# A change to a kernel

A Trainium2 kernel in raw Bass. Each change is traced through the code before it is run; then its result is given, and at the end why.

## The inputs

From the reference program:

~~~python
D_MODEL = 1024
BATCH = 1
SEQ = 256
DEPTH = 2
GRID_W = 64
CTX_LEN = 256
EPS = 1e-6
CONV_DIM = 512
CONV_K = 31
MLSTM_HEADS = 4
MLSTM_DIM = 1024
MLSTM_HEAD_DIM = MLSTM_DIM // MLSTM_HEADS
MLSTM_CHUNK = 64
M_INIT = -1e30
ATTN_HEADS = 8
ATTN_KV_HEADS = 2
ATTN_GROUP = ATTN_HEADS // ATTN_KV_HEADS
ATTN_HEAD_DIM = 64
ATTN_DIM = ATTN_HEADS * ATTN_HEAD_DIM
KV_DIM = ATTN_KV_HEADS * ATTN_HEAD_DIM
Q_BLOCK = 128
ROPE_THETA = 10000.0
D_FF = 2816
FFN_CONV_K = 3
N_BRANCH = 3
IN_SIZES = (2 * CONV_DIM, 3 * MLSTM_DIM, MLSTM_DIM, 4 * MLSTM_HEADS, ATTN_DIM, KV_DIM, KV_DIM, N_BRANCH * D_MODEL)
N_IN = sum(IN_SIZES)
HEAD_DIM = 64
ROT_DIM = HEAD_DIM // 4
ROPE_THETA_2 = 500000.0
DIFF_HEADS = 4
DIFF_VDIM = 2 * HEAD_DIM
SB_HEADS = 8
MOBA_HEADS = 8
MOBA_BLOCK = 256
MOBA_TOPK = 3
MOBA_Q_CHUNK = 64
FFN_DIM = 2816
NORM_EPS = 1e-6
DIFF_QK_W = DIFF_HEADS * 2 * HEAD_DIM
DIFF_W = DIFF_HEADS * DIFF_VDIM
SB_W = SB_HEADS * HEAD_DIM
MOBA_W = MOBA_HEADS * HEAD_DIM
def setup_inputs(seed=0):
    out = dict(first_inputs(seed))
    for name, value in second_inputs(seed + 1).items():
        if name != "x":
            out[name + "_2"] = value
    return out
def setup_inputs(seed=0):
    import zlib
    import numpy as np
    out = dict(_drawn_inputs(seed))
    spreads = {}
    factors = {'norm1_w': 4.37,
     'norm2_w': 4.007,
     'branch_gate_b': 8.0,
     'conv_dw_b': 3.169,
     'conv_ln_w': 6.954,
     'conv_ln_b': 5.573,
     'mlstm_norm_w': 8.0,
     'q_norm_w': 8.0,
     'k_norm_w': 8.0,
     'ffn_conv_b': 3.202,
     'diff_norm_g_2': 16.924,
     'g_ffn1_pre_2': 11.202,
     'g_ffn1_post_2': 22.498,
     'g_mix_post_2': 12.475,
     'g_ffn2_pre_2': 15.287,
     'g_ffn2_post_2': 30.911,
     'lam_q1_2': 2.833,
     'g_mix_pre_2': 3.004}
    for name, (base, spread) in spreads.items():
        noise = np.random.default_rng([zlib.crc32(name.encode()), seed]).standard_normal(out[name].shape)
        drawn = base * np.exp(spread * noise) if base else spread * noise
        out[name] = jnp.asarray(drawn.astype(out[name].dtype))
    for name, factor in factors.items():
        out[name] = (out[name] * factor).astype(out[name].dtype)
    return out
~~~

## The kernel

This version passes the check below. Parts that the changes do not touch are left out, as marked.

~~~python
from contextlib import ExitStack
import numpy as np
import concourse.bass as bass
from concourse import mybir
F32 = mybir.dt.float32
ACT = mybir.ActivationFunctionType
ALU = mybir.AluOpType
AX = mybir.AxisListType
P = 128
D = 1024
KD = D // P
SEQ = 256
CTX = 256
NT = CTX + SEQ
X0 = CTX
# ... lines 16 to 26 left out
FF = 2816
FK = FF // P
# ... lines 29 to 49 left out
BANKS = 8
SUM_RING = 3
# ... lines 52 to 72 left out
    at, out = 0, {}
# ... lines 74 to 138 left out
        self.bank, self.n, self.per = bank, n, per
class Block:
    def __init__(self, slot, n, per, cols):
        self.slot, self.n, self.per, self.cols, self.after = slot, n, per, cols, None
# ... lines 143 to 145 left out
class Pair:
    def __init__(self, units, h, first):
        self.units, self.h, self.wide = units, h, h == 2 * P
        self.order = [1, 5, 2, 6, 3, 7, 4] if first else [1, 2, 7, 6, 5, 3, 4]
        if self.wide:
            two_six, one_seven, three_four, five = units
            self.at = {1: (one_seven, 0), 7: (one_seven, 1), 2: (two_six, 0), 6: (two_six, 1),
                       3: (three_four, 0), 4: (three_four, 1), 5: (five, 0)}
        else:
            y, x = units
            self.at = {1: (y, 0), 2: (y, 1), 6: (y, 2), 7: (y, 3), 5: (x, 0), 3: (x, 1), 4: (x, 2)}
        order = self.order
        self.opens = {p for i, p in enumerate(order) if all(self.at[o][0] is not self.at[p][0] for o in order[:i])}
        self.fills = {p for i, p in enumerate(order) if all(self.at[o][0] is not self.at[p][0] for o in order[i + 1:])}
    def unit(self, p):
        return self.at[p][0]
    def columns(self, p, n=1):
        a = self.at[p][1] * self.h
        return slice(a, a + n * self.h)
class Plan:
    def __init__(self):
        self.bank_uses, self.slot_uses = [0] * BANKS, [0] * RING
        self.bank_at = self.slot_at = 0
        self.units, self.blocks, self.weights, self.pairs, self.n_chunks = {}, {}, [], {}, 0
        self.per_bank, self.per_slot = [0] * BANKS, [0] * RING
    def take_units(self, name, n):
        out = []
        for _ in range(n):
            b = self.bank_at % BANKS
            out.append(Unit(b, self.bank_uses[b], self.per_bank))
            self.bank_uses[b] += 1
            self.bank_at += 1
        self.units.setdefault(name, []).extend(out)
        return out
    def take_at(self, name, b):
        self.units.setdefault(name, []).append(Unit(b, self.bank_uses[b], self.per_bank))
        self.bank_uses[b] += 1
    def filler2(self, i):
        name, first, g = filler_of(i)
        if g % 2 == 0:
            self.take_blocks(name, "v2" if name == "sv2" else "gt2", 1, SLOT, first)
        self.take_at(name, 6 + g % 2)
        self.blocks[name][-1].after = self.units[name][-1]
# ... lines 189 to 199 left out
        units, blocks = self.take_units(name, n_units), self.take_blocks(name, dram, n_blocks, cols, first)
        for b, block in enumerate(blocks):
            block.after = units[((b + 1) * n_units + n_blocks - 1) // n_blocks - 1]
    def paired_down(self, name, first_chunk):
        for p in range(KD // 2):
            units = self.pair(name, P)
            for c in range(3):
                block = self.take_blocks(name, name, 1, 4 * HALF_TILES[c] * P, 3 * p + c)[0]
                block.after = units[1] if c == 2 else Chunk(1, first_chunk + 2 * p + c)
    def pair(self, name, h, leads=True):
        units = self.take_units(name, 4 if h == 2 * P else 2)
        pairs = self.pairs.setdefault(name, [])
        pairs.append(Pair(units, h, leads and not pairs))
        return units
    def pair_in(self, name, h, j, leads=False):
        units = self.pair(name, h, leads)
# ... lines 216 to 238 left out
        units = self.pair(name, h, True)
        block.after = units[2] if h == 2 * P else units[1]
# ... lines 241 to 260 left out
    plan = Plan()
# ... lines 262 to 336 left out
        units, blocks = plan.take_units(f"pj{l}", KD), plan.take_blocks(f"pj{l}", f"pj{l}", 2, SLOT)
# ... lines 338 to 366 left out
    plan.before2 = (list(plan.bank_uses), list(plan.slot_uses))
    plan.bank_at += -plan.bank_at % BANKS
    plan.slot_at += -plan.slot_at % RING
    plan.per_bank, plan.per_slot = [0] * BANKS, [0] * RING
# ... lines 371 to 405 left out
        plan.per_bank[b] = plan.bank_uses[b] - plan.before2[0][b]
    for s in range(RING):
        plan.per_slot[s] = plan.slot_uses[s] - plan.before2[1][s]
    plan.weights1, plan.weights2 = plan.weights[:n_weights], plan.weights[n_weights:]
# ... lines 410 to 441 left out
    at, out = 0, []
# ... lines 443 to 446 left out
class Tally:
    def __init__(self):
        self.made, self.taken = {}, {}
    def sent(self, sem, n=1):
        self.made[sem.name] = self.made.get(sem.name, 0) + n
        return self.made[sem.name]
    def at(self, sem, n):
        return n
    def next(self, sem, n=1):
        self.taken[sem.name] = self.taken.get(sem.name, 0) + n
        return self.taken[sem.name]
def build(nc, dram, out, plan, weights):
    ctx = ExitStack()
    with ctx:
        def sb(name, cols):
            return ctx.enter_context(nc.sbuf_tensor(name, [P, cols], F32))
        def sem(name):
            return ctx.enter_context(nc.semaphore(name))
# ... lines 465 to 473 left out
        res, hn = cut(res_t, 0, KD, NT), cut(h_t, 0, KD, NT)
# ... lines 475 to 480 left out
        wsum = cut(mixer_t, 0, SUM_RING, 3, NT)
# ... lines 482 to 484 left out
        at = iter(range(0, 480))
# ... lines 486 to 499 left out
        mark = little(1)
# ... lines 501 to 503 left out
        ident, ones, bd = cst("ident", P), cst("ones", P), cst("bd", P)
        eps, one = cst("eps"), cst("one")
# ... lines 506 to 530 left out
        merged2, yb = cut(osig_t, 0, KD, SEQ), cut(osig_t, 2048, KD, SEQ)
# ... lines 532 to 569 left out
        hnorm2, sq2, rope_t = cut(turned_t, 0, KD, SEQ), cut(turned_t, 2048, KD, SEQ), cut(turned_t, 2048, 2, SEQ)
        swapped = [cut(region_b, 0, KD, SEQ), cut(region_b, 5120, KD, SEQ)]
        dsq = cut(region_b, 4864, 2, 2, SEQ)
        bank = [ctx.enter_context(nc.psum_tensor(f"bank{b}", [P, 512], F32)) for b in range(BANKS)]
        conditions_landed, inputs_landed = sem("conditions_landed"), sem("inputs_landed")
        parameters_landed, constants_landed = sem("parameters_landed"), sem("constants_landed")
        slot_landed = [sem(f"slot{s}_landed") for s in range(RING)]
        bank_full = [sem(f"bank{b}_full") for b in range(BANKS)]
        bank_free = [sem(f"bank{b}_free") for b in range(BANKS)]
        out_stored = sem("out_stored")
        act_step, dve_step = sem("act_step"), sem("dve_step")
        cc_cleared, silu_c, mod_ready, res_ready, sq_ready, post_sq = (sem(n) for n in (
            "cc_cleared", "silu_c", "mod_ready", "res_ready", "sq_ready", "post_sq"))
        sum_ready, rstd_ready, scaled, h_ready, h2_ready, gate_abs = (sem(n) for n in (
            "sum_ready", "rstd_ready", "scaled", "h_ready", "h2_ready", "gate_abs"))
        gate_ln, gate_am, v_room, warg_ready, w_exp, pw_ready = (sem(n) for n in (
            "gate_ln", "gate_am", "v_room", "warg_ready", "w_exp", "pw_ready"))
        hr_ready, hnorm_ready, asq_ready, ars_ready, ars_used, aqn_ready = (sem(n) for n in (
            "hr_ready", "hnorm_ready", "asq_ready", "ars_ready", "ars_used", "aqn_ready"))
        aqk_ready, amax_ready, aexp_ready, anorm_ready, zarg_ready, apt_ready = (sem(n) for n in (
            "aqk_ready", "amax_ready", "aexp_ready", "anorm_ready", "zarg_ready", "apt_ready"))
        conv_done, lnx_ready, lsq_ready, lnr_ready, lnz_ready = (sem(n) for n in (
            "conv_done", "lnx_ready", "lsq_ready", "lnr_ready", "lnz_ready"))
        conv_h, merged_ready, cv_mid, silu_ready, hid_ready, lam_prod = (sem(n) for n in (
            "conv_h", "merged_ready", "cv_mid", "silu_ready", "hid_ready", "lam_prod"))
        rope_ready, ob_ready = (sem(n) for n in (
            "rope_ready", "ob_ready"))
        sums_made, sums_used, one_copied, hid2_ready, turned_ready, mix_step, chunk_done = (sem(n) for n in (
            "sums_made", "sums_used", "one_copied", "hid2_ready", "turned_ready", "mix_step", "chunk_done"))
        gains_ready = sem("gains_ready")
        qk_pair, swap_landed = sem("qk_pair"), [sem(f"swap{i}_landed") for i in range(2)]
        pre_sq, pre_sum, mix_scaled, hnorm2_ready = sem("pre_sq"), sem("pre_sum"), sem("mix_scaled"), sem("hnorm2_ready")
        isums_made, isums_used, conv_gated, osig_ready, aq_copied = (sem(n) for n in (
# ... lines 603 to 608 stand in the diff
            per_layer = use.per[use.bank if isinstance(use, Unit) else use.slot]
            n = use.n
            if i.__class__ is not int or i:
# ... lines 612 to 615 left out
        def emptied(eng, u, l=0):
            eng.wait_ge(bank_free[u.bank], count(u, 0, l) + 1)
# ... lines 618 to 635 left out
        def _(sp):
            inputs = [(con[:, 0:NCON_FIRST], dram["con"][:, 0:NCON_FIRST]), (res[:, :, 0:CTX], dram["ctx"]),
                      (res[:, :, X0:NT], dram["x"])]
            def wait_done(b, i=0, i_step=0, l=0):
# ... lines 640 to 643 left out
                else:
                    sp.wait_ge(bank_full[b.after.bank], count(b.after, i, l, i_step) + 1)
# ... lines 646 to 713 left out
        def _(pe):
            T = Tally()
            def begin(u, i=0, l=0, step=1):
                n = count(u, i, l, step)
                if n.__class__ is not int or n > 0:
                    pe.wait_ge(bank_free[u.bank], n)
# ... lines 720 to 730 left out
            def gemm(name, src, c0, c1, l=0, ready=None, after=None):
                units, blocks = plan.units[name], plan.blocks[name]
                n_full = len(blocks) // RING
                def body(i, first, n):
                    for r in range(n):
                        b = blocks[first + r]
                        landed(b, i, l)
                        for m in range(2):
                            u = units[2 * (first + r) + m]
                            begin(u, i, l)
                            product(bank[u.bank][:, 0:c1 - c0], b, m * KD, src, c0, c1,
                                    ready=(lambda k: pe.wait_ge(ready, T.next(ready)))
                                    if ready is not None and first + r + m == 0 and i.__class__ is int else None
                                    ).then_inc(bank_full[u.bank], 1)
# ... lines 745 to 760 left out
            def column_sums(name, lhs, src_tiles, waits, l=0, midway=None):
                u = plan.units[name][0]
                begin(u, 0, l)
                n = src_tiles[0].shape[-1]
                for k, s in enumerate(src_tiles):
                    if midway and k == len(src_tiles) // 2:
                        midway()
                    for w in waits[k]:
                        pe.wait_ge(w, T.next(w))
                    mm = nc.tensor.matmul(bank[u.bank][:, 0:n], lhs, s, start=k == 0, stop=k == len(src_tiles) - 1)
                mm.then_inc(bank_full[u.bank], 1)
            def norm_sums(name, c0, l=0, midway=None):
                column_sums(name, ones, [hn[:, k, c0:NT] for k in range(KD)], [[sq_ready]] * KD, l, midway)
            def norm_sum(name, c0, l=0):
                column_sums(name, ones, [hn[:, 0, c0:NT]], [[sum_ready]], l)
# ... lines 776 to 781 left out
            def rows(l, c):
# ... lines 783 to 787 left out
                mm.then_inc(bank_full[u.bank], 1)
            def rows_half(l, c, half):
# ... lines 790 to 794 left out
                row_products(u, b, half).then_inc(bank_full[u.bank] if half else chunk1_done, 1)
            def columns(l, c):
# ... lines 797 to 799 left out
                nc.tensor.transpose(bank[u.bank][:, 0:P], mrow[:, ROW_PLACE[c], :], ident).then_inc(bank_full[u.bank], 1)
# ... lines 801 to 808 left out
            def value_tile(l, h, t):
# ... lines 810 to 817 left out
                mm.then_inc(bank_full[u.bank], 1)
            def mlstm(l, full):
# ... lines 820 to 824 left out
                def weights_of(h, d):
# ... lines 826 to 828 left out
                    for n, u in enumerate(plan.units[f"pv{l}.{h}.{d}"]):
# ... lines 830 to 835 left out
                        mm.then_inc(bank_full[u.bank], 1)
                def running_max(h, d):
# ... lines 838 to 840 left out
                    nc.tensor.matmul(bank[u.bank][:, 0:NT - c0], ident[:, row:row + 1].to_broadcast([P, P]),
                                     gA[:, c0:NT], start=True, stop=True).then_inc(bank_full[u.bank], 1)
                def turn_head(h):
                    pe.wait_ge(hnorm_ready, T.next(hnorm_ready))
                    for f, u in enumerate(plan.units[f"hT{l}.{h}"]):
# ... lines 846 to 849 left out
                        mm.then_inc(bank_full[u.bank], 1)
                for h in range(HEADS):
                    for j, u in enumerate(plan.units[f"qk{l}.{h}"]):
# ... lines 853 to 857 left out
                        mm.then_inc(bank_full[u.bank], 1)
# ... lines 859 to 874 left out
            def head_norms(l, full):
                def after(m):
                    if 1 <= m <= 5:
# ... lines 878 to 881 left out
                        nc.tensor.matmul(bank[u.bank][:, 0:SEQ], cst("rot1", P), qa[:, i, X0:NT], start=True, stop=True
                                         ).then_inc(bank_full[u.bank], 1)
                    if m < 5:
# ... lines 885 to 888 left out
                        nc.tensor.matmul(bank[u.bank][:, 0:NT - c0], bd, asq[:, m % 2, c0:NT], start=True, stop=True
                                         ).then_inc(bank_full[u.bank], 1)
                return after
            def attention1(l, last_head, c0):
                def gate_half(m, half):
# ... lines 894 to 900 left out
                    if half:
                        mm.then_inc(bank_full[u.bank], 1)
                pe.wait_ge(aqk_ready, T.next(aqk_ready, 5))
                jobs = attention_jobs(l)
                def scores(n):
# ... lines 906 to 908 left out
                    for z, u in enumerate(plan.units[f"as{l}.{n}"]):
                        nc.tensor.matmul(bank[u.bank][:, 0:keys],
                                         qa[z * DH:(z + 1) * DH, i, q0 + q * P:q0 + (q + 1) * P],
                                         qa[z * DH:(z + 1) * DH, 4, 0:keys], start=True, stop=True
                                         ).then_inc(bank_full[u.bank], 1)
                def turn(n):
                    _, keys, _, _ = jobs[n]
                    emptied(pe, plan.units[f"as{l}.{n}"][1])
                    for q, u in enumerate(plan.units[f"at{l}.{n}"]):
# ... lines 918 to 921 left out
                        mm.then_inc(bank_full[u.bank], 1)
                def values(n):
                    _, keys, _, _ = jobs[n]
                    u = plan.units[f"ao{l}.{n // 2}"][0]
                    begin(u)
# ... lines 927 to 931 left out
                    mm.then_inc(bank_full[u.bank], 1)
                for n in range(-2, len(jobs)):
# ... lines 934 to 937 left out
                    if n >= 0 and n % 2:
                        values(n)
                    for m, half in gate_parts(l, n):
# ... lines 941 to 947 stand in the diff
                    return lambda k: ring[:, s, i, k * P:(k + 1) * P]
                operands = {1: (quarter(0), act.b11, "b11"), 2: (quarter(1), act.b21, "b21"), 7: (quarter(2), act.t3, "t3"),
                            6: (summed(1), act.t2, "t2"), 5: (summed(0), act.t1, "t1"), 3: (summed(2), act.b22, "b22"),
                            4: (quarter(3), act.t4, "t4")}
                sums_before = {5: 1, 7: 2, 6: 3, 3: 4}
                waited = 0
                landed(b, 0, l)
                for x, p in enumerate(pair.order):
                    if midway and x == 4:
                        midway()
                    lhs, rhs, what = operands[p]
                    u = pair.unit(p)
                    if begins and p in pair.opens:
                        begin(u, 0, l)
                    if sums_before.get(p, 0) > waited:
                        pe.wait_ge(made, T.next(made, sums_before[p] - waited))
                        waited = sums_before[p]
                    for k in range(n):
                        act.wait(what, k)
                        mm = nc.tensor.matmul(bank[u.bank][:, pair.columns(p)], lhs(k), rhs(k),
                                              start=begins and p in pair.opens and k == 0,
                                              stop=ends and p in pair.fills and k == n - 1)
                    if ends and p in pair.fills:
# ... lines 971 to 976 stand in the diff
                    self.b11, self.b21 = (lambda k: src[:, k0 + k, c0:c0 + h]), (lambda k: src[:, k0 + n + k, c0:c0 + h])
                    self.t3 = t3 or (lambda k: src[:, k0 + k, c0 + h:c0 + 2 * h])
                    self.b22 = lambda k: src[:, k0 + n + k, c0 + h:c0 + 2 * h]
                    self.t1, self.t2, self.t4 = t1, t2, t4
                    self.wait = wait
            def in_pairs(l, c0):
# ... lines 983 to 987 left out
                def in_pair(name, j, x, midway=None):
                    pair = plan.pairs[name][j]
                    t1, t2, t4, t3 = in_turned(l, pair.wide)
                    act = Halves(hn, lambda k: t1[:, k, :], lambda k: t2[:, k, :], lambda k: t4[:, k, :], 0, KD // 2,
                                 0 if pair.wide else X0, pair.h, lead_wait if x == 0 else lambda what, k: None,
# ... lines 993 to 996 left out
            def merge1(l, c0, in_pair):
                h, w = (NT - c0) // 2, NT - c0
                for j in range(KD // 2):
# ... lines 1000 to 1005 left out
                    for m in (2 * j, 2 * j + 1):
                        u = plan.units[f"ap{l}"][m]
                        begin(u)
                        product(bank[u.bank][:, 0:w], b, 4 * (m % 4), oat, c0, NT, 4).then_inc(bank_full[u.bank], 1)
# ... lines 1010 to 1062 left out
            for l in range(DEPTH):
# ... lines 1064 to 1088 left out
                product(bank[uk.bank][:, 0:NT], b, 0, hn, 0, NT).then_inc(bank_full[uk.bank], 1)
# ... lines 1090 to 1094 left out
                mm.then_inc(bank_full[uv.bank], 1)
# ... lines 1096 to 1105 left out
                mm.then_inc(bank_full[u.bank], 1)
# ... lines 1107 to 1111 left out
                def place_gates():
# ... lines 1113 to 1115 left out
                    nc.tensor.matmul(bank[u.bank][:, :], cst("place", P), gbuf[:, 2, :], start=True, stop=True
                                     ).then_inc(bank_full[u.bank], 1)
# ... lines 1118 to 1140 left out
                for x, u in enumerate(plan.units[f"gateT{l}"]):
# ... lines 1142 to 1145 left out
                    mm.then_inc(bank_full[u.bank], 1)
                attention1(l, mlstm(l, full), c0)
                pe.wait_ge(conv_h, T.next(conv_h, CK))
                for m, u in enumerate(plan.units[f"pj{l}"]):
# ... lines 1150 to 1153 left out
                    product(bank[u.bank][:, 0:NT - c0], b, 4 * (m % 4), cacc, c0, NT, CK).then_inc(bank_full[u.bank], 1)
# ... lines 1155 to 1167 left out
            def ffn(f, l):
                base = (DEPTH + 2 * l + f - 1) * (FK + 3 * KD // 2) + 12 * (l + f - 1)
                for j, b in enumerate(plan.blocks[f"f{f}up"]):
                    act = Halves(hn, lambda k: hn[:, k, 0:P], lambda k: hn[:, 4 + k, 0:P], lambda k: hn[:, k, P:2 * P],
                                 0, KD // 2, X0, P, up_wait if j == 0 else lambda what, k: None)
                    seven(b, (base + j) % SUM_RING, plan.pairs[f"f{f}up"][j], KD // 2, act, sums_made, sums_used, True, True, l)
# ... lines 1174 to 1180 left out
                for q, b in enumerate(plan.blocks[f"f{f}dn"]):
                    p, c = divmod(q, 3)
                    n = HALF_TILES[c]
                    act = Halves(hid2, lambda k, c=c: hid2_t[0][:, 4 * c + k, :], lambda k, c=c: hid2_t[1][:, 4 * c + k, :],
# ... lines 1185 to 1194 stand in the diff
                begin(u, 0, l)
                pe.wait_ge(lam_prod, T.next(lam_prod))
                nc.tensor.matmul(bank[u.bank][:, 0:2], ones, lamp, start=True, stop=True).then_inc(bank_full[u.bank], 1)
                base = (DEPTH + 2 * l + 1) * (FK + 3 * KD // 2) + (l + 1) * 12 - 12
                for j, b in enumerate(plan.blocks["qk2"]):
                    act = Halves(hn, lambda k: hn[:, k, 0:P], lambda k: hn[:, 4 + k, 0:P], lambda k: hn[:, k, P:2 * P],
                                 0, KD // 2, X0, P, up_wait if j == 0 else lambda what, k: None, lambda k: hn[:, 4 + k, P:2 * P])
                    seven(b, (base + j) % SUM_RING, plan.pairs["qk2"][j], KD // 2, act, sums_made, sums_used, True, True, l)
# ... lines 1203 to 1206 left out
                def value_part(u, b, t, ks):
                    cols = tile(b, 0, 2 * KD).rearrange("p (m k c) -> p k m c", m=2, k=KD)
                    for k in ks:
                        mm = nc.tensor.matmul(bank[u.bank][:, 0:2 * P].rearrange("p (m c) -> p m c", m=2),
                                              hnorm2[:, k, t * P:(t + 1) * P], cols[:, k],
                                              start=k == 0, stop=k == KD - 1)
                    return mm
                for x, b in enumerate(plan.blocks["v2"]):
                    landed(b, 0, l)
                    for t in range(2):
                        u = plan.units["v2"][2 * x + t]
                        begin(u, 0, l)
                        value_part(u, b, t, range(KD)).then_inc(bank_full[u.bank], 1)
                def filler_half(i, half):
# ... lines 1221 to 1232 left out
                    if half:
                        mm.then_inc(bank_full[u.bank], 1)
# ... lines 1235 to 1239 left out
                def scores(n):
# ... lines 1241 to 1249 left out
                    for x, (ta, a, tb, b, o) in enumerate(parts):
                        for z, u in enumerate(units):
                            mm = nc.tensor.matmul(bank[u.bank][:, o], qk2[z * DH:(z + 1) * DH, ta, a],
                                                  qk2[z * DH:(z + 1) * DH, tb, b], start=True, stop=True)
                            if x:
                                mm.then_inc(bank_full[u.bank], 1)
                def turn(n):
# ... lines 1257 to 1269 left out
                    mm.then_inc(bank_full[u.bank], 1)
                def values(n):
# ... lines 1272 to 1292 left out
                    mm.then_inc(bank_full[u.bank], 1)
                for n in range(-2, 24):
# ... lines 1295 to 1302 left out
                    if n in DIFF_NORM_AT:
                        x = DIFF_NORM_AT.index(n)
                        u = plan.units["dnorm"][x]
                        begin(u, 0, l)
                        pe.wait_ge(asq_ready, T.next(asq_ready))
                        nc.tensor.matmul(bank[u.bank][:, :].rearrange("p (a c) -> p a c", a=2), ones, dsq[:, x],
                                         start=True, stop=True).then_inc(bank_full[u.bank], 1)
                for b in GATE_ORDER:
# ... lines 1311 to 1314 left out
                    for m, u in enumerate(plan.units[f"pj2.{b}"]):
                        x = plan.blocks[f"pj2.{b}"][m // 4]
                        if m % 4 == 0:
                            landed(x, 0, l)
                        begin(u, 0, l)
# ... lines 1320 to 1326 stand in the diff
        def _(act):
            A = Tally()
            a_ = nc.scalar.activation
# ... lines 1330 to 1335 left out
            def full_bank(u, i=0, l=0, step=1):
                act.wait_ge(bank_full[u.bank], count(u, i, l, step) + 1)
# ... lines 1338 to 1348 left out
            def squares(src, c0, wait, ready):
                for k in range(KD):
                    wait(k)
                    a_(hn[:, k, c0:NT], src(k), ACT.Square).then_inc(ready, 1)
# ... lines 1353 to 1373 left out
            def out_squares(l, c0, p):
                act.wait_ge(res0_ready, A.next(res0_ready))
                a_(hn[:, 2 * p:2 * p + 2, c0:NT], res[:, 2 * p:2 * p + 2, c0:NT], ACT.Square).then_inc(post_sq, 2)
                A.sent(post_sq, 2)
            def dn_squares(p):
                act.wait_ge(res1_ready, A.next(res1_ready))
                a_(hn[:, 2 * p:2 * p + 2, :], res[:, 2 * p:2 * p + 2, :], ACT.Square).then_inc(post_sq, 2)
                A.sent(post_sq, 2)
            def pre_gain(name, l, p):
                for k in (2 * p, 2 * p + 1):
                    a_(hn[:, k, X0:NT], res[:, k, X0:NT], ACT.Copy, scale=p2(l, name, k)).then_inc(h2_ready, 1)
            def pre_square(p):
                a_(sq2[:, 2 * p:2 * p + 2, :], res[:, 2 * p:2 * p + 2, X0:NT], ACT.Square).then_inc(pre_sq, 1)
# ... lines 1387 to 1465 left out
            def conv_norm(l, c0, n):
                if n == MEAN_AT + 1:
                    for m in range(CK):
                        act.wait_ge(lnx_ready, A.next(lnx_ready))
                        a_(lsq[:, m, c0:NT], cacc[:, m, c0:NT], ACT.Square).then_inc(lsq_ready, 1)
# ... lines 1471 to 1507 left out
            for l in range(DEPTH):
# ... lines 1509 to 1546 left out
                for j in range(KD // 2):
# ... lines 1548 to 1555 left out
                    if j == 0:
# ... lines 1557 to 1559 left out
                        a_(gbuf[:, 1, :], gbuf[:, 1, :], ACT.Ln, bias=one).then_inc(gate_ln, 1)
# ... lines 1561 to 1660 left out
            def layer2(l):
# ... lines 1662 to 1669 left out
                    first_pair()
                    rstd_of(plan.units[name][0], SEQ, D, rstd[:, X0:NT], rstd_ready, l)
                def post(name, raw):
# ... lines 1673 to 1680 stand in the diff
                    full_bank(y, 0, l)
                    if before is not None:
                        emptied(act, before, l)
# ... lines 1684 to 1694 left out
                    A.next(hid2_ready, 2)
                def post_pairs(name, raw, gain):
                    table(EXP_LN)
# ... lines 1698 to 1707 stand in the diff
                            a_(yb[:, m, :], yb[:, m, :], ACT.Copy, scale=hpost[:, gain + m:gain + m + 1])
                    rstd_of(plan.units[name][0], SEQ, D, rstd[:, X0:NT], rstd_ready, l)
                pre("f1pre", lambda: first_product(0, plan.units["f1up"][0], None))
# ... lines 1711 to 1734 left out
                def exps(n):
# ... lines 1736 to 1740 left out
                    else:
# ... lines 1742 to 1744 left out
                        a_(au2[:, n % 2, :], au2[:, n % 2, :], ACT.Ln, bias=one).then_inc(aexp_ready, 1)
# ... lines 1746 to 1786 left out
                post("mpost", "wo2")
# ... lines 1788 to 1792 left out
        def _(dve):
            V = Tally()
            v = nc.vector
            def full_bank(u, i=0, l=0, step=1):
                dve.wait_ge(bank_full[u.bank], count(u, i, l, step) + 1)
            def step(ins):
                ins.then_inc(dve_step, 1)
# ... lines 1800 to 1812 stand in the diff
            partial = [0]
            def own_residual():
                dve.wait_ge(res_ready, V.at(res_ready, V.made["res_ready"]))
            def norm1(l, c0, gain, after_half=None, modulate=None):
                dve.wait_ge(rstd_ready, V.next(rstd_ready))
                for k in range(KD):
# ... lines 1819 to 1822 left out
                    for half, (a, b) in enumerate(((0, CTX), (X0, NT))):
                        if a < c0:
                            continue
                        ins = v.scalar_tensor_tensor(hn[:, k, a:b], res[:, k, a:b], gain[:, k, 1 - half:2 - half],
# ... lines 1827 to 1862 left out
            def mlstm(l, full):
# ... lines 1864 to 1867 left out
                def weights_of(h, d):
# ... lines 1869 to 1881 left out
                    def weigh(x):
# ... lines 1883 to 1888 left out
                        else:
                            ins.then_inc(pw_ready, 1)
                            V.sent(pw_ready)
                            dve.wait_ge(pw_ready, V.at(pw_ready, V.made["pw_ready"]))
                            v.tensor_copy(mark, one).then_inc(bank_free[u.bank], 1)
# ... lines 1894 to 1954 left out
            def head_norm(l, full):
# ... lines 1956 to 1965 left out
                def turn(i):
# ... lines 1967 to 1973 left out
                    dve.wait_ge(ars_used, V.at(ars_used, V.made["ars_used"]))
                    v.tensor_tensor(xl, xl, atmp, ALU.add).then_inc(aqk_ready, 1)
                    V.sent(aqk_ready)
                    dve.wait_ge(aqk_ready, V.at(aqk_ready, V.made["aqk_ready"]))
# ... lines 1978 to 2014 left out
            def conv_norm(l, c0):
# ... lines 2016 to 2025 left out
                v.tensor_copy(mark, one).then_inc(bank_free[u.bank], 1)
# ... lines 2027 to 2034 left out
            def merge(l, c0, w, pairs, in_last):
# ... lines 2036 to 2107 left out
                dve.wait_ge(res0_ready, V.at(res0_ready, V.made["res0_ready"]))
            taps_made, tap_step = [0] * DEPTH, [0] * CK
            def conv_taps(l, c0, n):
                seg = slice(0, 2) if c0 == 0 else slice(1, 2)
# ... lines 2112 to 2137 left out
            FFN2 = FK + 3 * KD // 2 + 12
# ... lines 2139 to 2158 left out
            def halves1(src, k0, n, c0, h, sums_, made, each, part=0, t3=None):
# ... lines 2160 to 2167 left out
                if part in (0, 2):
                    if each:
                        dve.wait_ge(made, V.next(made, each))
                    dve.wait_ge(turned1_ready, V.made["turned1_ready"])
# ... lines 2172 to 2218 left out
            def mix_first(pair, dst, first):
                h, seg = pair.h, dst[:, 0:4 * pair.h].rearrange("p (s c) -> p s c", c=pair.h)
# ... lines 2221 to 2232 left out
                v.tensor_tensor(seg[:, 2], bank[u.bank][:, pair.columns(7)], seg[:, 1], ALU.add).then_inc(bank_free[u.bank], 1)
            def mix_last(pair, dst):
                h, seg = pair.h, dst[:, 0:4 * pair.h].rearrange("p (s c) -> p s c", c=pair.h)
# ... lines 2236 to 2247 left out
                v.tensor_tensor(seg[:, 1:3], bank[u.bank][:, pair.columns(3, 2)].rearrange("p (s c) -> p s c", c=h),
                                seg[:, 1:3], ALU.add).then_inc(bank_free[u.bank], 1)
            def first_modulation(l, half):
# ... lines 2251 to 2259 left out
                dve.wait_ge(mod_ready, V.at(mod_ready, V.made["mod_ready"]))
# ... lines 2261 to 2267 left out
            for l in range(DEPTH):
# ... lines 2269 to 2295 left out
                def conv_product(j):
                    dve.wait_ge(conv_gated, V.next(conv_gated))
                    x, seg = in_mix(l, conv_mix(l, j)), slice(0, 2) if full else slice(1, 2)
# ... lines 2299 to 2356 left out
                def segs(a):
# ... lines 2358 to 2431 left out
                dve.wait_ge(res1_ready, V.at(res1_ready, V.made["res1_ready"]))
            v.tensor_copy(mark, one).then_inc(res_ready, KD)
            V.made["res_ready"] = KD
            def layer2(l):
# ... lines 2436 to 2458 left out
                def sums(x):
                    if x == per_layer:
                        if l + 1 < DEPTH:
                            sums_of(l + 1, 0)
                    elif x == per_layer + 1:
                        if l + 1 < DEPTH:
                            sums_of(l + 1, 1)
                    else:
                        sums_of(l, x)
                def halves(src, k0, n, c0, t1, t2, t4, made, upto, part=0, t3=None):
                    b11, b12 = src[:, k0:k0 + n, c0:c0 + P], src[:, k0:k0 + n, c0 + P:c0 + 2 * P]
                    b21, b22 = src[:, k0 + n:k0 + 2 * n, c0:c0 + P], src[:, k0 + n:k0 + 2 * n, c0 + P:c0 + 2 * P]
                    dve.wait_ge(made, upto)
# ... lines 2472 to 2474 left out
                    if part in (0, 2):
                        dve.wait_ge(turned_ready, V.made["turned_ready"])
# ... lines 2477 to 2483 left out
                def mix_y(j, y, dst):
                    dve.wait_ge(one_copied, V.next(one_copied))
                    full_bank(y, 0, l)
                    seg = dst.rearrange("p (s c) -> p s c", c=P)
                    v.tensor_tensor(seg[:, 0:2], bank[y.bank][:, P:3 * P].rearrange("p (s c) -> p s c", c=P),
# ... lines 2489 to 2501 stand in the diff
                    name, base = f"f{f}dn", (f - 1) * FFN2 + FK
                    units = plan.units[name]
                    for p in range(KD // 2):
                        for c in range(3):
                            if 3 * p + c + 2 < 3 * KD // 2:
                                sums(base + 3 * p + c + 2)
                        if p:
                            mix_x(units[2 * p - 2], units[2 * p - 1], yb[:, 2 * p - 2:2 * p, :].rearrange("p a c -> p (a c)"))
                        if p == KD // 2 - 1:
                            sums(FK + 3 * KD // 2 if f == 1 else per_layer)
                            sums((FK + 3 * KD // 2 if f == 1 else per_layer) + 1)
                        mix_y(p, units[2 * p], yb[:, 2 * p:2 * p + 2, :].rearrange("p a c -> p (a c)"))
                        if p >= 2:
                            if p > 2:
                                own(partial[0])
                            dve.wait_ge(post_sq, V.next(post_sq, 2 if p == 2 else 1))
                            ins = v.tensor_tensor(hn[:, 0:2, X], hn[:, 0:2, X], hn[:, 2 * p - 2:2 * p, X], ALU.add)
                            if p < KD // 2 - 1:
# ... lines 2520 to 2532 stand in the diff
                    both = [P, 2, SEQ]
                    def add(k, scaled_at):
                        own(scaled_at)
                        v.tensor_tensor(res[:, k:k + 2, X], res[:, k:k + 2, X], yb[:, k:k + 2, :], ALU.add).then_inc(res_ready, 2)
                        V.sent(res_ready, 2)
                    for k in range(0, KD, 2):
                        last = step(v.tensor_tensor(yb[:, k:k + 2, :], yb[:, k:k + 2, :],
                                                    rstd[:, X].unsqueeze(1).to_broadcast(both), ALU.mult))
# ... lines 2541 to 2545 left out
                def up(name):
                    base = (int(name[1]) - 1) * FFN2
# ... lines 2548 to 2580 left out
                for j in range(12):
# ... lines 2582 to 2596 left out
                    if j < 8:
                        emptied(dve, units[2 * j + 1], l)
                        v.tensor_copy(mark, one).then_inc(qk_pair, 1)
# ... lines 2600 to 2604 left out
                for i in range(2):
                    dve.wait_ge(swap_landed[i], 16 * 6 * (l + 1))
                    for x in range(4):
# ... lines 2608 to 2614 left out
                        dve.wait_ge(rope_ready, V.at(rope_ready, V.made["rope_ready"]))
# ... lines 2616 to 2758 left out
def layouts(inp):
# ... lines 2760 to 2767 left out
    for l in range(DEPTH):
# ... lines 2769 to 2781 left out
        pair = interleaved(f["ffn_conv_w"][l][:, :FF], f["ffn_conv_w"][l][:, FF:])
# ... lines 2783 to 2856 left out
~~~

## The check

Each version is built for the chip and then run in the instruction-level simulator with its race detector on. The run must end, and the outputs must be finite and agree with the reference within bounds. A version can fail by a data race, a semaphore race, a deadlock, NaN or inf, wrong values, a read of memory that it has not written, or a refusal by the build. The simulator fills memory that was never written with NaN and refuses most reads of bytes that still belong to an earlier tile.

## Change 1, to the kernel above

~~~diff
--- before.py
+++ after.py
@@ -603,6 +603,7 @@
             "isums_made", "isums_used", "conv_gated", "osig_ready", "aq_copied"))
         branch_gated, res0_ready, lsq_summed = sem("branch_gated"), sem("res0_ready"), sem("lsq_summed")
         last_sq, gates1_ready, gates2_ready = sem("last_sq"), sem("gates1_ready"), sem("gates2_ready")
+        fifth_summed, outer_mixed = sem("fifth_summed"), sem("outer_mixed")
         psums_made, psums_used, one1_copied, taps_done, turned1_ready, chunk1_done, res1_ready = (sem(n) for n in (
             "psums_made", "psums_used", "one1_copied", "taps_done", "turned1_ready", "chunk1_done", "res1_ready"))
         def count(use, i=0, l=0, step=1):
@@ -941,7 +942,7 @@
                         gate_half(m, half)
                     if 0 <= n + 1 < len(jobs):
                         turn(n + 1)
-            def seven(b, s, pair, n, act, made, used, begins, ends, l=0, ring=wsum, midway=None):
+            def seven(b, s, pair, n, act, made, used, begins, ends, l=0, ring=wsum, midway=None, fifth=None):
                 def quarter(q):
                     return lambda k: tile(b, q * n + k)
                 def summed(i):
@@ -971,6 +972,8 @@
                         mm.then_inc(bank_full[u.bank], 1)
                     if p == 3:
                         mm.then_inc(used, 1)
+                    if p == 5 and fifth:
+                        mm.then_inc(fifth, 1)
                 return mm
             class Halves:
                 def __init__(self, src, t1, t2, t4, k0, n, c0, h, wait, t3=None):
@@ -1185,10 +1188,20 @@
                                  lambda k, c=c: hid2_t[2][:, 4 * c + k, :], 8 * c, n, 0, P,
                                  down_wait if p == 0 else lambda what, k: None)
                     last = seven(b, (base + FK + q) % SUM_RING, plan.pairs[f"f{f}dn"][p], n, act, sums_made, sums_used,
-                                 c == 0, c == 2, l)
+                                 c == 0, c == 2, l, fifth=fifth_summed if q == 3 * KD // 2 - 1 else None)
                     if c < 2:
                         last.then_inc(chunk_done, 1)
-                column_sums(f"f{f}post", ones, [hn[:, k, X0:NT] for k in (0, 1, 6, 7)], [[sum_ready], [], [last_sq], []], l)
+                u = plan.units[f"f{f}post"][0]
+                begin(u, 0, l)
+                pe.wait_ge(sum_ready, T.next(sum_ready))
+                for k in range(2):
+                    nc.tensor.matmul(bank[u.bank][:, 0:SEQ], ones, hn[:, k, X0:NT], start=k == 0, stop=False)
+                segs = hnorm2[:, 0:2, :].rearrange("p a (s c) -> p (a s) c", c=P)
+                pe.wait_ge(last_sq, T.next(last_sq))
+                nc.tensor.matmul(bank[u.bank][:, 0:SEQ].rearrange("p (s c) -> p s c", c=P), ones, segs[:, 0:4:3], start=False, stop=False)
+                pe.wait_ge(last_sq, T.next(last_sq))
+                nc.tensor.matmul(bank[u.bank][:, P:SEQ], ones, segs[:, 1], start=False, stop=True)
+                nc.tensor.matmul(bank[u.bank][:, 0:P], ones, segs[:, 2], start=False, stop=True).then_inc(bank_full[u.bank], 1)
             def layer2(l):
                 ffn(1, l)
                 u = plan.units["lam"][0]
@@ -1320,7 +1333,7 @@
                         product(bank[u.bank][:, 0:SEQ], x, 4 * (m % 4), ob2[:, 4 * b:4 * b + 4], 0, SEQ, 4
                                 ).then_inc(bank_full[u.bank], 1)
                 gemm("wo2", merged2, 0, SEQ, l, ready=merged_ready)
-                norm_sum("mpost", X0, l)
+                column_sums("mpost", ones, [hn[:, k, X0:NT] for k in (0, 6, 7)], [[sum_ready], [last_sq], [last_sq]], l)
                 ffn(2, l)
             layers(layer2)
         @block.scalar
@@ -1673,8 +1686,9 @@
                     table(EXP_LN)
                     for m, u in enumerate(plan.units[raw]):
                         full_bank(u, 0, l)
-                        a_(hn[:, m, X0:NT], bank[u.bank][:, 0:SEQ], ACT.Square).then_inc(post_sq, 1)
-                        A.sent(post_sq)
+                        squared = post_sq if m < KD - 2 else last_sq
+                        a_(hn[:, m, X0:NT], bank[u.bank][:, 0:SEQ], ACT.Square).then_inc(squared, 1)
+                        A.sent(squared)
                         a_(yb[:, m, :], bank[u.bank][:, 0:SEQ], ACT.Copy, scale=p2(l, name, m)).then_inc(bank_free[u.bank], 1)
                     rstd_of(plan.units[name][0], SEQ, D, rstd[:, X0:NT], rstd_ready, l)
                 def first_product(j, y, before):
@@ -1698,10 +1712,18 @@
                     units = plan.units[raw]
                     for p in range(KD // 2):
                         first_product(p, units[2 * p], units[2 * p - 4] if p >= 2 else None)
-                        emptied(act, units[2 * p + 1], l)
-                        squared = post_sq if p < KD // 2 - 1 else last_sq
-                        a_(hn[:, 2 * p:2 * p + 2, X0:NT], yb[:, 2 * p:2 * p + 2, :], ACT.Square).then_inc(squared, 1)
-                        act.wait_ge(squared, A.sent(squared))
+                        if p < KD // 2 - 1:
+                            emptied(act, units[2 * p + 1], l)
+                            a_(hn[:, 2 * p:2 * p + 2, X0:NT], yb[:, 2 * p:2 * p + 2, :], ACT.Square).then_inc(post_sq, 1)
+                            act.wait_ge(post_sq, A.sent(post_sq))
+                        else:
+                            squares = hnorm2[:, 0:2, :].rearrange("p a (s c) -> p (a s) c", c=P)
+                            segs = yb[:, KD - 2:KD, :].rearrange("p a (s c) -> p (a s) c", c=P)
+                            act.wait_ge(outer_mixed, A.next(outer_mixed))
+                            a_(squares[:, 0:4:3], segs[:, 0:4:3], ACT.Square).then_inc(last_sq, 1)
+                            emptied(act, units[2 * p + 1], l)
+                            a_(squares[:, 1:3], segs[:, 1:3], ACT.Square).then_inc(last_sq, 1)
+                            act.wait_ge(last_sq, A.sent(last_sq, 2))
                         if p == 0:
                             act.wait_ge(gains_ready, l + 1)
                         for m in (2 * p, 2 * p + 1):
@@ -1800,13 +1822,13 @@
                 return V.sent(dve_step)
             def own(n):
                 dve.wait_ge(dve_step, V.at(dve_step, n))
-            def summed(k, c0):
+            def summed(k, c0, n=KD):
                 dve.wait_ge(post_sq, V.next(post_sq))
                 if k > 1:
                     own(partial[0])
                 if k:
                     ins = v.tensor_tensor(hn[:, 0, c0:NT], hn[:, 0, c0:NT], hn[:, k, c0:NT], ALU.add)
-                    if k < KD - 1:
+                    if k < n - 1:
                         partial[0] = step(ins)
                     else:
                         ins.then_inc(sum_ready, 1)
@@ -2489,13 +2511,18 @@
                                     one2[:, j % 2, :].unsqueeze(1).to_broadcast([P, 2, P]), ALU.add).then_inc(mix_step, 1)
                     dve.wait_ge(mix_step, V.at(mix_step, V.sent(mix_step)))
                     v.tensor_tensor(seg[:, 2], bank[y.bank][:, 3 * P:4 * P], seg[:, 1], ALU.add).then_inc(bank_free[y.bank], 1)
-                def mix_x(y, x, dst):
-                    full_bank(x, 0, l)
+                def mix_x(y, x, dst, fifth=None, outer=mix_step):
+                    if fifth:
+                        dve.wait_ge(fifth, V.next(fifth))
+                    else:
+                        full_bank(x, 0, l)
                     seg = dst.rearrange("p (s c) -> p s c", c=P)
                     dve.wait_ge(bank_free[y.bank], count(y, 0, l) + 1)
                     v.tensor_tensor(seg[:, 1:4:2], seg[:, 1:3], bank[x.bank][:, 0:P].unsqueeze(1).to_broadcast([P, 2, P]),
-                                    ALU.add).then_inc(mix_step, 1)
-                    dve.wait_ge(mix_step, V.at(mix_step, V.sent(mix_step)))
+                                    ALU.add).then_inc(outer, 1)
+                    dve.wait_ge(outer, V.at(outer, V.sent(outer)))
+                    if fifth:
+                        full_bank(x, 0, l)
                     v.tensor_tensor(dst[:, P:3 * P], bank[x.bank][:, P:3 * P], dst[:, P:3 * P], ALU.add
                                     ).then_inc(bank_free[x.bank], 1)
                 def post_pairs(f):
@@ -2520,13 +2547,13 @@
                                 partial[0] = step(ins)
                             else:
                                 ins.then_inc(sum_ready, 1)
-                    mix_x(units[6], units[7], yb[:, 6:8, :].rearrange("p a c -> p (a c)"))
+                    mix_x(units[6], units[7], yb[:, 6:8, :].rearrange("p a c -> p (a c)"), fifth_summed, outer_mixed)
                     rescaled(f == 1 or l + 1 < DEPTH)
                 def post(raw):
-                    for k in range(KD):
-                        summed(k, X0)
-                        if k in (KD - 3, KD - 2):
-                            sums(FFN2 + k - KD + 3)
+                    for k in range(KD - 2):
+                        summed(k, X0, KD - 2)
+                        if k >= KD - 4:
+                            sums(FFN2 + k - KD + 4)
                     rescaled(True)
                 def rescaled(norm_follows):
                     dve.wait_ge(rstd_ready, V.next(rstd_ready))
~~~

### Trace

**Step 1. The hunks, in order.**
- Semaphores: adds `fifth_summed` and `outer_mixed`.
- `seven`: takes `fifth=None`; with it, the last matmul of product 5 increments that semaphore.
- PE `ffn`: passes `fifth_summed` only for `q == 3 * KD // 2 - 1`, which is q = 11 (p = 3, c = 2). The post sum is now written out: two `hn` tiles, then four 128-column segments of `hnorm2`.
- PE `mpost`: sums `hn` tiles 0, 6 and 7 on `sum_ready`, `last_sq`, `last_sq`.
- ACT `post`: m = 6, 7 signal `last_sq`.
- ACT `post_pairs`: the last pair is squared in two pieces into `hnorm2[:, 0:2]`.
- DVE `summed`: takes a length n.
- DVE `mix_x`: may wait on `fifth` for its first add and on the full bank for its second.
- DVE `post_pairs` and `post`: the last `mix_x` gets the new semaphores; `post` folds six tiles.

**Step 2. Semaphore counts.** Per `ffn` call PE sends one `fifth_summed`, and DVE takes one through `V.next(fifth)`. DVE sends one `outer_mixed`, and ACT takes one through `A.next(outer_mixed)`. `last_sq` gets two from `post_pairs` and two from `post`, and PE takes two at each. ACT's own wait uses `A.sent(last_sq, 2)`, the total after both. The increments come from ACT alone, whose queue the Trainium skill's PSUM page calls strict FIFO. The counts agree.

**Step 3. `post` for the mixer.** ACT signals `post_sq` for m = 0..5. DVE runs k = 0..5: k = 0 only waits, k = 1..4 step `partial`, and k = 5 meets `k < n - 1` as 5 < 5, false, so it signals `sum_ready`. PE then adds tile 0 (holding 0..5), tile 6 and tile 7. `sums` runs at k = 4, 5 with FFN2 + 0 and FFN2 + 1, the same arguments as before at k = 5, 6. Values and waits hold.

**Step 4. Do the four segments land in the right columns?** `yb[:, 6:8]` as segments is: 0 = tile 6 low half, 1 = tile 6 high, 2 = tile 7 low, 3 = tile 7 high. `segs[:, 0:4:3]` selects 0 and 3, giving columns 0:128 and 128:256. Then segment 1 goes to `P:SEQ` and segment 2 to `0:P`. Each half gets both tiles. The first matmul has `start=k == 0` over all 256 columns, so the later ones accumulate. The sum is right.

**Step 5. Are segments 0 and 3 final when ACT squares them?** The first add of `mix_x` writes `seg[:, 1:4:2]`, segments 1 and 3, from segments 1 and 2, and increments `outer`. Segment 3 is then final. The second add writes `dst[:, P:3 * P]`, segments 1 and 2, disjoint from what ACT reads. ACT reads 1:3 only after `emptied(act, units[2 * p + 1], l)`, the second add's increment. This closes for `yb`, apart from segment 0, whose writer stands in the left-out part of `first_product`.

**Step 6. Is `hnorm2` free?** It is `cut(turned_t, 0, KD, SEQ)`. Earlier PE readers such as `value_part` come before the down product on the PE queue; ACT writes only after `outer_mixed`, which follows `fifth_summed`, a PE increment from the last down block. MATMULs complete in program order, so those reads are over. PE reads the squares after `last_sq`. Whether `hid2_t` shares `turned_t` is in left-out lines and stays open. The local name `squares` shadows a function only inside `post_pairs`, where the printed lines do not call it.

**Step 7. What lies in the bank that DVE now reads early?** For `h == P` the `Pair` puts `5: (x, 0), 3: (x, 1), 4: (x, 2)`: all three in unit x, one bank, columns 0:128, 128:256, 256:384. Pair 3 is not first in its name, so its order is `[1, 2, 7, 6, 5, 3, 4]`. In block q = 11, product 5 ends and increments `fifth_summed`; PE then goes on with products 3 and 4, whose matmuls write `bank[x.bank]` columns 128:384 on all 128 partitions. `bank_full[x.bank]` comes only after 4, since `fills` holds 4 for x.

**Step 8. What does DVE do between those two signals?** The last `mix_x` has `dve.wait_ge(fifth, V.next(fifth))` in place of `full_bank(x, 0, l)`. Its next wait is `bank_free[y.bank]`, DVE's own earlier increment from `mix_y`. Then it reads `bank[x.bank][:, 0:P]`. `full_bank(x, 0, l)` follows that read.

**Step 9. Does anything keep PE off the bank meanwhile?** Between 5 and 3, PE's only wait is `pe.wait_ge(made, ...)`, since `sums_before` gives 3 the value 4 against 3 already waited. That is `sums_made` for block 11. DVE issues those sums in the p = 3, c ≤ 2 loop or earlier (`3 * p + c + 2`, so block 11 is reached at index 9), before the last `mix_x`. `act.wait` is empty, because `down_wait` serves only p = 0. No wait on the PE side concerns DVE's read of x. The bytes are disjoint, but the bank and the quadrants are the same.

**Step 10. Is that a fault when columns differ?** The Trainium skill's page on PSUM says a TensorE write and a VectorE read in one bank × quadrant at once raise a collision, disjoint columns included, and that guarding must go by bank, not address. By that page the hardware allows such a read mid-group when it is synchronised; here `fifth_summed` orders it after product 5 but nothing orders it against products 3 and 4. The old code closed this with `full_bank(x)` first. Timing may spread the accesses: DVE has `mix_y`, a `post_sq` wait and an add to do after product 6, while PE has products 5, 3 and 4. That is chance, not order.

**Step 11. The rest.** The wait graph has no loop: PE's sum needs ACT's squares, which need DVE's adds, which need PE's earlier products. Operands are legal: VectorE takes at most one PSUM input in each add, and ACT squares SBUF to SBUF in `post_pairs`.

**Step 12. Weighing.** The arithmetic and counts hold. The one fault is the unordered DVE read of x's bank beside PE's writes for products 3 and 4, met first at the end of the first `ffn(1, 0)`. A detector that judges banks should report it; one that compared only bytes, or only times, could let it go by. The forecast is a PSUM bank conflict.

Verdict before the run: it fails with a data race (chance of passing: 27 in 100).

### Result

The version failed with a data race.

~~~text
PsumBankConflict: PSUM bank conflict (core 0): DVE READ(bank4) and the earlier PE WRITE(bank4) both use PSUM bank 4, partitions 0-31, and nothing orders them: the earlier instruction is PE instruction #6683 and engine DVE is only synchronized with PE instructions through #6677.
Prior Instruction I-9476 :  PE Matmult out=[dt.float32@bank4_set+256:[[512, 128], [1, 128]]] in=[dt.float32@region_a_set+9728:[[12304, 128], [1, 128]], dt.float32@weight_ring_set+3456:[[8192, 128], [1, 128]]] start_tensor_calc=False stop_tensor_calc=True tile_size=(128, 128) tile_position=(0, 0)  update:S[bank4_full]++1
Current Instruction I-24164 : DVE TensorTensor wait:S[bank3_free]>=99 out=[dt.float32@region_o_set+3712:[[4096, 128], [256, 2], [1, 128]]] in=[dt.float32@region_o_set+3712:[[4096, 128], [1, 256]], dt.float32@bank4_set:[[512, 128], [0, 2], [1, 128]]] op=AluOpType.add  update:S[outer_mixed]++1
~~~

## Trying a fix

Steps 7 to 10 found this. The message's DVE READ of bank4 from column 0, updating `outer_mixed`, is the first add of the last `mix_x`; PE #6683, updating `bank4_full` at +256, is product 4. DVE's knowledge stops at #6677, consistent with `fifth_summed`. The first add needs `full_bank(x, 0, l)` ahead of it.

~~~diff
--- before.py
+++ after.py
@@ -604,5 +604,5 @@
         branch_gated, res0_ready, lsq_summed = sem("branch_gated"), sem("res0_ready"), sem("lsq_summed")
         last_sq, gates1_ready, gates2_ready = sem("last_sq"), sem("gates1_ready"), sem("gates2_ready")
-        fifth_summed, outer_mixed = sem("fifth_summed"), sem("outer_mixed")
+        outer_mixed = sem("outer_mixed")
         psums_made, psums_used, one1_copied, taps_done, turned1_ready, chunk1_done, res1_ready = (sem(n) for n in (
             "psums_made", "psums_used", "one1_copied", "taps_done", "turned1_ready", "chunk1_done", "res1_ready"))
@@ -943,5 +943,5 @@
                     if 0 <= n + 1 < len(jobs):
                         turn(n + 1)
-            def seven(b, s, pair, n, act, made, used, begins, ends, l=0, ring=wsum, midway=None, fifth=None):
+            def seven(b, s, pair, n, act, made, used, begins, ends, l=0, ring=wsum, midway=None):
                 def quarter(q):
                     return lambda k: tile(b, q * n + k)
@@ -973,6 +973,4 @@
                     if p == 3:
                         mm.then_inc(used, 1)
-                    if p == 5 and fifth:
-                        mm.then_inc(fifth, 1)
                 return mm
             class Halves:
@@ -1189,5 +1187,5 @@
                                  down_wait if p == 0 else lambda what, k: None)
                     last = seven(b, (base + FK + q) % SUM_RING, plan.pairs[f"f{f}dn"][p], n, act, sums_made, sums_used,
-                                 c == 0, c == 2, l, fifth=fifth_summed if q == 3 * KD // 2 - 1 else None)
+                                 c == 0, c == 2, l)
                     if c < 2:
                         last.then_inc(chunk_done, 1)
@@ -2512,9 +2510,6 @@
                     dve.wait_ge(mix_step, V.at(mix_step, V.sent(mix_step)))
                     v.tensor_tensor(seg[:, 2], bank[y.bank][:, 3 * P:4 * P], seg[:, 1], ALU.add).then_inc(bank_free[y.bank], 1)
-                def mix_x(y, x, dst, fifth=None, outer=mix_step):
-                    if fifth:
-                        dve.wait_ge(fifth, V.next(fifth))
-                    else:
-                        full_bank(x, 0, l)
+                def mix_x(y, x, dst, outer=mix_step):
+                    full_bank(x, 0, l)
                     seg = dst.rearrange("p (s c) -> p s c", c=P)
                     dve.wait_ge(bank_free[y.bank], count(y, 0, l) + 1)
@@ -2522,6 +2517,4 @@
                                     ALU.add).then_inc(outer, 1)
                     dve.wait_ge(outer, V.at(outer, V.sent(outer)))
-                    if fifth:
-                        full_bank(x, 0, l)
                     v.tensor_tensor(dst[:, P:3 * P], bank[x.bank][:, P:3 * P], dst[:, P:3 * P], ALU.add
                                     ).then_inc(bank_free[x.bank], 1)
@@ -2548,5 +2541,5 @@
                             else:
                                 ins.then_inc(sum_ready, 1)
-                    mix_x(units[6], units[7], yb[:, 6:8, :].rearrange("p a c -> p (a c)"), fifth_summed, outer_mixed)
+                    mix_x(units[6], units[7], yb[:, 6:8, :].rearrange("p a c -> p (a c)"), outer_mixed)
                     rescaled(f == 1 or l + 1 < DEPTH)
                 def post(raw):
~~~

With `full_bank(x, 0, l)` first, both adds of every `mix_x` follow products 5, 3 and 4, so no PE write meets the read. `outer_mixed` still releases segments 0 and 3 to ACT before the second add, and the split squares and shorter fold stay. `fifth_summed` goes on both sides, so no count is left open. The remaining risk is a second fault behind the first: the reuse of `hnorm2`, or the segment matmuls' stop flags. Neither outweighs the closed order. Chance of passing: 86 in 100.

The patched version stopped with an error in the simulator.

~~~text
RuntimeError: I-9485: start=False matmul into bank5 outside an open accumulation group in that PSUM bank (none started, already stopped, or the data belongs to another group): missing start=True?
~~~

### A second try, on top of the first

The first try cured the bank conflict; this refusal is another fault, which the first one hid. The message names a `start=False` matmul, I-9485, into bank5 with no accumulation group open. Counting one instruction for each wait and matmul from product 4, I-9476, the post sum has `begin` and the `sum_ready` wait, two `hn` matmuls, a wait, the outer segments, a wait, segment 1 as I-9484 and segment 2 as I-9485. The numbers may have shifted between builds, but the code agrees: the change's matmul into `P:SEQ` has `stop=True`, which closes the bank's group, and the one into `0:P` follows with `start=False`. Step 4 weighed only the start flag. The repair must leave the group open until its last matmul. `seven` does so already, stopping once per unit, and `column_sums` stops at its last tile.

~~~diff
--- before.py
+++ after.py
@@ -1199,5 +1199,5 @@
                 nc.tensor.matmul(bank[u.bank][:, 0:SEQ].rearrange("p (s c) -> p s c", c=P), ones, segs[:, 0:4:3], start=False, stop=False)
                 pe.wait_ge(last_sq, T.next(last_sq))
-                nc.tensor.matmul(bank[u.bank][:, P:SEQ], ones, segs[:, 1], start=False, stop=True)
+                nc.tensor.matmul(bank[u.bank][:, P:SEQ], ones, segs[:, 1], start=False, stop=False)
                 nc.tensor.matmul(bank[u.bank][:, 0:P], ones, segs[:, 2], start=False, stop=True).then_inc(bank_full[u.bank], 1)
             def layer2(l):
~~~

The group now opens at the first `hn` tile over all 256 columns and stops once, at the segment 2 matmul that increments `bank_full`. A stop over only part of the columns is already how `seven` ends a unit, so reading both halves afterwards should be accepted. No count changes. The remaining risk is a race over `hnorm2` or the squares later in the run, which this early stop could have hidden. Chance of passing: 87 in 100.

The patched version passed the check.

The run confirms both patches together in the simulator; the patched version was not run on a chip. The first cures the bank conflict, and the second cures the early stop that the simulator refused. Given up is the overlap of the first add of the last `mix_x` with products 3 and 4, and `fifth_summed` with it. The split squares, `outer_mixed` and the shorter fold in `post` stay. The printed code shows no other place to mend.

## Why change 1 failed

The deciding rule is that of the first message, and the Trainium skill's page on PSUM agrees: guard by bank × quadrant, whatever the columns. Before the change, `full_bank(x, 0, l)` stood ahead of the first add, and `bank_full` comes only after product 4. A chip would be harmed whenever the accesses overlap, by `PSUM_COLLISION` and wrong reads; not run.

The second rule is the simulator's: for matmuls like these, on all 128 partitions, one with `start=False` needs a group that is still open in its bank, as the message puts it, and `stop=True` closes the group even when it covers only part of the columns. Before the change, `column_sums` kept this rule with `stop=k == len(src_tiles) - 1`. By the same page the last-matmul flag has no observable effect on trn2, so this refusal stands for no wrong sum there, and the second patch only satisfies the simulator; the first one removes the fault that a chip would meet.

The trace in hindsight. The forecast of a PSUM bank conflict was right, and steps 7 to 9 decided it. Step 12's "The one fault" is false: the second run showed another, and step 4 had passed the post sum on its start flag alone. Step 5 is false in one point: the writer of segment 0 is printed, in `mix_y`, as `v.tensor_tensor(seg[:, 0:2], ...)`. DVE waits for that add through `mix_step` before it increments `outer_mixed`, so the step's conclusion stands. Step 6 left the sharing of `hid2_t` with `turned_t` to left-out lines. The patched version keeps the writes to `hnorm2` but puts them after product 4, so its pass does not settle that question for the earlier start. Step 12's doubt about a detector comparing only bytes or times is settled: it asks whether anything orders the two. Its `ffn(1, 0)` is likely, but the message names no layer.

To carry over. When a wait for a whole PSUM bank is replaced by a wait for part of an accumulation, list the matmuls still to be issued into that bank before its full signal; disjoint columns give no protection, so move the early part to another bank or to other quadrants, or keep the full wait. When a sum in one PSUM bank is split into more matmuls, all on all 128 partitions, set the stop flag on the last one alone.
